# A change to a kernel

A Trainium2 kernel in Tile for eight cores. Each change is traced through the code before it is run; then its result is given, and at the end why.

## The inputs

From the reference program:

~~~python
D_MODEL = 2048
BATCH = 1
SEQ = 512
DEPTH = 1
CHUNK = 64
N_MIXERS = 2
N_RWKV = (DEPTH + N_MIXERS - 1) // N_MIXERS
N_MAMBA = DEPTH // N_MIXERS
RWKV_HEAD = 64
RWKV_HEADS = D_MODEL // RWKV_HEAD
LORA_DECAY = 96
LORA_ICLR = 96
LORA_VALUE = 64
LORA_GATE = 256
GN_EPS = 64e-5
SSM_INNER = 2 * D_MODEL
SSM_HEAD = 64
SSM_HEADS = SSM_INNER // SSM_HEAD
SSM_GROUPS = 8
SSM_HPG = SSM_HEADS // SSM_GROUPS
SSM_STATE = 128
SSM_CONV = 4
SSM_BC = SSM_GROUPS * SSM_STATE
SSM_CONV_DIM = SSM_INNER + 2 * SSM_BC
SSM_PROJ = SSM_INNER + SSM_CONV_DIM + SSM_HEADS
FFN_HIDDEN = 5504
FFN_CONV = 3
RMS_EPS = 1e-6
N_MOD = 6
kernel_name = "rwkv7_mamba2_convffn_sandwich_adaln_trunk"
~~~

The reference program's inputs, by name, type and shape, before any split over the cores:

~~~text
x: bfloat16 [1, 512, 2048]
c: bfloat16 [1, 2048]
ada_w: bfloat16 [2048, 12288]
ada_b: bfloat16 [12288]
ada_table: bfloat16 [1, 12288]
norm_mix_pre: bfloat16 [1, 2048]
norm_mix_post: bfloat16 [1, 2048]
norm_ffn_pre: bfloat16 [1, 2048]
norm_ffn_post: bfloat16 [1, 2048]
rwkv_mu: bfloat16 [1, 6, 2048]
rwkv_w_rkv: bfloat16 [1, 3, 2048, 2048]
rwkv_w0: bfloat16 [1, 2048]
rwkv_w1: bfloat16 [1, 2048, 96]
rwkv_w2: bfloat16 [1, 96, 2048]
rwkv_a0: bfloat16 [1, 2048]
rwkv_a1: bfloat16 [1, 2048, 96]
rwkv_a2: bfloat16 [1, 96, 2048]
rwkv_v0: bfloat16 [0, 2048]
rwkv_v1: bfloat16 [0, 2048, 64]
rwkv_v2: bfloat16 [0, 64, 2048]
rwkv_g1: bfloat16 [1, 2048, 256]
rwkv_g2: bfloat16 [1, 256, 2048]
rwkv_k_k: bfloat16 [1, 2048]
rwkv_k_a: bfloat16 [1, 2048]
rwkv_r_k: bfloat16 [1, 32, 64]
rwkv_ln_w: bfloat16 [1, 2048]
rwkv_ln_b: bfloat16 [1, 2048]
rwkv_w_o: bfloat16 [1, 2048, 2048]
ssm_w_in: bfloat16 [0, 2048, 10304]
ssm_conv_w: bfloat16 [0, 4, 6144]
ssm_conv_b: bfloat16 [0, 6144]
ssm_dt_bias: bfloat16 [0, 64]
ssm_a_log: bfloat16 [0, 64]
ssm_d: bfloat16 [0, 64]
ssm_norm: bfloat16 [0, 4096]
ssm_w_out: bfloat16 [0, 4096, 2048]
ffn_w_in: bfloat16 [1, 2048, 11008]
ffn_conv_w: bfloat16 [1, 3, 11008]
ffn_conv_b: bfloat16 [1, 11008]
ffn_w_out: bfloat16 [1, 5504, 2048]
~~~

## The kernel

This version passes the check below. Parts that the changes do not touch are left out, as marked.

~~~python
from contextlib import ExitStack
import ml_dtypes
import numpy as np
import concourse.bass as bass
from concourse import mybir
F = mybir.dt.float32
BF = mybir.dt.bfloat16
A = mybir.AluOpType
ACT = mybir.ActivationFunctionType
GROUPS = [list(range(8))]
ALL = ("core_a", "core_b", "hbm")
D = 2048
T = 512
EXPM05 = 0.6065306597126334
PSUM = bass.MemoryType.PSUM
# ... lines 16 to 38 left out
def _consts():
    bf = ml_dtypes.bfloat16
    p = np.arange(128)
    ident = np.eye(128, dtype=np.float32)
    same = (p[:, None] // 32) == (p[None, :] // 32)
# ... lines 44 to 46 left out
    ones_bd = ((p[:, None] // 64) == (p[None, :] // 64)).astype(np.float32)
# ... lines 48 to 56 left out
    cf = np.concatenate([low, up, id32, bd32, (p[:, None] // 8 == p[None, :] // 8) / float(D)], 1).astype(np.float32)
    sel = (p[None, :] % 8 == np.arange(8)[:, None]).astype(np.float32)
    return cb, cf, sel.astype(bf)
def kernel(tc, ins, outs):
    nc = tc.nc
    V, S, G, PE = nc.vector, nc.scalar, nc.gpsimd, nc.tensor
    out = outs[0]
    rid = nc.sync.partition_id()
# ... lines 65 to 67 left out
    sel_d = nc.inline_tensor(sel_np, name="cst_s")
    root = ExitStack()
    def pool(name, bufs=1, space=None, stack=root, side="left"):
        if space is None:
            return stack.enter_context(tc.tile_pool(name=name, bufs=bufs, side=side))
        return stack.enter_context(tc.tile_pool(name=name, bufs=bufs, space=space))
    with root:
        cp = pool("cst")
        cb = cp.tile([128, cb_np.shape[1]], BF, name="cb")
        cf = cp.tile([128, cf_np.shape[1]], F, name="cf")
        ident = cb[:, 0:128]
        m_k = cb[:, 128:512]
        ones_bd = cb[:, 512:640]
        mean_bd = cb[:, 640:768]
        id64 = cb[:, 768:832]
        cent_bd = cb[:, 832:960]
        low_bd = cb[:, 960:1088]
        sel_a, sel_b = cb[:, 1088:1144], cb[:, 1144:1200]
# ... lines 86 to 92 stand in the diff
        xr = cp.tile([128, 4, 256], BF, name="xr")
        frow = cp.tile([48, 128], BF, name="frow")
        st2 = cp.tile([128, 32], F, name="st2")
        crow = cp.tile([16, 128], BF, name="crow")
        nc.sync.dma_start(out=crow[:], in_=ins["c"].rearrange("o (k p) -> (o k) p", p=128))
        b20 = cp.tile([128, 4], F, name="b20")
        G.memset(b20[0:32, 3:4], 0.5)
        G.memset(b20[32:64, 3:4], 1.0)
        G.memset(b20[:, 0:1], 6.931471805599453)
        G.memset(b20[:, 1:2], 64e-5)
        G.memset(b20[:, 2:3], 1e-6)
        th = cp.tile([16, 128], F, name="th")
        S.activation(th[:], crow[:], ACT.Tanh, scale=0.5)
        ph = ExitStack()
        px = ExitStack()
        pps = ExitStack()
        pp = pool("prep", stack=pps)
        hp_ = pool("ph", stack=ph)
        xp = pool("px", stack=px, side="right")
        xs = [xp.tile([128, D], BF, name=f"x{tb}") for tb in range(4)]
# ... lines 113 to 122 left out
        ada_v = ins["ada_w"].rearrange("(k p) (j r c) -> r p k j c", p=128, j=6, r=8)
        bt = ins["ada_b"].rearrange("(j r c) -> r j c", j=6, r=8)
        tt_ = ins["ada_table"].rearrange("o (j r c) -> r o j c", j=6, r=8)
# ... lines 126 to 135 left out
        for tb in range(4):
# ... lines 137 to 175 left out
        cT = cp.tile([128, 16], BF, name="cT")
# ... lines 177 to 191 left out
        with tc.collective(replica_groups=GROUPS, shared_outs=[grow[:]], sems=1) as cc:
            inc = cc.remote_dma_broadcast_einops(
                grow[:], srow[:].rearrange("p j c -> p (j c)"), remote_sem=cc.sems[0], repeat="R p f -> S (R p) f")
            cc.wait_inc(cc.sems[0], inc, acquire=[grow[:]])
        for tb in range(4):
# ... lines 197 to 216 left out
        for k in range(16):
            pt = ps_t.tile([128, T], BF, name="pt")
            for tb in range(4):
                PE.transpose(pt[:, tb * 128 : (tb + 1) * 128], xs[tb][:, k * 128 : (k + 1) * 128], ident)
            if k % 8 not in (0, 3, 6):
                S.activation(hT[:, k, 8:520], pt[:], ACT.Identity, scale=g1T[:, 0, k : k + 1], bias=g1T[:, 1, k : k + 1])
            else:
                V.tensor_scalar(hT[:, k, 8:520], pt[:], g1T[:, 0, k : k + 1], g1T[:, 1, k : k + 1], op0=A.mult, op1=A.add)
            (G if k % 4 == 1 else V).tensor_tensor(xx[:, k, :], hT[:, k, 7:519], hT[:, k, 8:520], op=A.subtract)
            if k > 1:
                lora1(k - 2)
        PE.transpose(pst2[:, 128:142], vrow[96:110, :], ident[96:110, 96:110])
        V.tensor_copy(vT[:, 96:110], pst2[:, 128:142])
        w0T, a0T, kkT, kaT, lnw, lnb, rkT = (vT[:, 96 + 2 * i : 98 + 2 * i] for i in range(7))
        omka = cp.tile([128, 2], F, name="omka")
        V.tensor_scalar(omka[:], kaT, -1.0, 1.0, op0=A.mult, op1=A.add)
        S.activation(st2[:, 30:31], st[:, 7:8], ACT.Tanh)
        pa.close()
        lora1(14)
        lora1(15)
        px.close()
        ms = ExitStack()
        ms.enter_context(tc.manual_schedule(engines={mybir.EngineType.PE, mybir.EngineType.Activation, mybir.EngineType.DVE, mybir.EngineType.Pool}))
        S.activation(lab[:, 8:264], plo[:, 0:256], ACT.Copy)
        V.tensor_copy(lab[:, 264:520], plo[:, 256:512])
        ld = pp.tile([128, 2, T], F, name="ld", tag="ld")
        aT = pp.tile([128, 2, T], BF, name="aT")
        gT = pp.tile([128, 2, T], BF, name="gT")
        rT = pp.tile([128, 2, T], BF, name="rT")
        kT = pp.tile([128, 2, T], BF, name="kT")
        vvT = pp.tile([128, 2, T], BF, name="vvT")
        mp = pool("mix", bufs=6, stack=ph)
# ... lines 249 to 254 stand in the diff
        def big(name, dt=BF, p_=None):
            return (p_ or sp1).tile([128, 2, T], dt, name=name)
        kk0, sq = big("kk0"), big("sq")
        rn = sp1.tile([128, 2, T], F, name="rn")
        rnb = big("rnb")
        cs = big("cs", F)
        e1s = sp1.tile([128, 2, 16, 34], BF, name="e1s")
        G.memset(e1s[:, :, :, 0:2], 1.0)
# ... lines 263 to 269 left out
        def premix(j, m):
            pre[j, m] = mq.tile([128, 2, T], BF, name=f"q{j}{m}")
            for i in range(2):
                k = 2 * m + i
                S.activation(pre[j, m][:, i, :], xx[:, k, :], ACT.Copy, scale=muT[:, j, k : k + 1])
                done.add((j, k))
        t1s = {}
        def mix(j, m):
            t1 = pre.pop((j, m), None) or mp.tile([128, 2, T], BF, name="t1")
            for i in range(2):
                k = 2 * m + i
                if j == 1 and i and m > 1:
                    S.activation(t1[:, i, :], xx[:, k, :], ACT.Copy, scale=muT[:, j, k : k + 1])
# ... lines 283 to 285 left out
            (G if pool_ else V).tensor_tensor(t1[:], t1[:], hT[:, 2 * m : 2 * m + 2, 8:520], op=A.add)
            t1s[j, 2 * m], t1s[j, 2 * m + 1] = t1[:, 0, :], t1[:, 1, :]
        mixes = [(j, m) for j in (1, 0, 2) for m in range(8)]
        def ahead(n):
            while n > 0 and mixes:
                mix(*mixes.pop(0))
                n -= 1
        def project(j, dst, side=()):
            pr_ = [ps_r.tile([128, T], F, name=f"prk{c}") for c in range(2)]
            for k in range(16):
                for c in range(2):
                    PE.matmul(pr_[c][:], lhsT=w_rkv[:, j, k, c * 128 : (c + 1) * 128], rhs=t1s[j, k], start=(k == 0), stop=(k == 15))
                if k % 2:
                    ahead(1)
                for f in side[k : k + 1]:
                    f()
            for c in range(2):
                S.activation(dst[:, c, :], pr_[c][:], ACT.Copy)
        def s_zero():
# ... lines 305 to 310 stand in the diff
            S.activation(ld[:, c, :], pz[:], ACT.Sigmoid, bias=w0T[:, c : c + 1])
        def low_a(c):
            pz = ps_k.tile([128, T], F, name="pk")
            PE.matmul(pz[:], lhsT=a2[:, c * 128 : (c + 1) * 128], rhs=lga[:], start=True, stop=True)
            S.activation(aT[:, c, :], pz[:], ACT.Sigmoid, bias=a0T[:, c : c + 1])
        def low_g(c):
            cs_ = slice(c * 128, (c + 1) * 128)
            pz = ps_l.tile([128, T], F, name="pl")
            PE.matmul(pz[:], lhsT=g2[:, 0, cs_], rhs=lgg[:, 0, :], start=True, stop=False)
            PE.matmul(pz[:], lhsT=g2[:, 1, cs_], rhs=lgg[:, 1, :], start=False, stop=True)
            S.activation(gT[:, c, :], pz[:], ACT.Copy)
        def s_kk0():
            for c in range(2):
                V.tensor_scalar(kk0[:, c, :], kT[:, c, :], kkT[:, c : c + 1], None, op0=A.mult)
            S.activation(sq[:], kk0[:], ACT.Square)
        def s_norm():
            for c in range(2):
                pss = ps_k.tile([128, T], F, name="pk")
                PE.matmul(pss[:], lhsT=ones_bd, rhs=sq[:, c, :], start=True, stop=True)
                V.tensor_scalar(rn[:, c, :], pss[:], 1e-24, None, op0=A.max)
        def s_ln():
            S.activation(rnb[:], rn[:], ACT.Abs_reciprocal_sqrt)
        def s_cs(c):
            V.tensor_tensor_scan(cs[:, c, :], seg[:], ld[:, c, :], 0.0, op0=A.mult, op1=A.add)
        def s_exp(c):
            S.activation(e1[:, c], ch(cs[:, c, :]), ACT.Exp, scale=-EXPM05)
            S.activation(e2[:, c, :], cs[:, c, :], ACT.Exp, scale=EXPM05)
        def s_k2():
            for c in range(2):
                V.tensor_scalar(k2[:, c, :], aT[:, c, :], kaT[:, c : c + 1], omka[:, c : c + 1], op0=A.mult, op1=A.add)
# ... lines 341 to 351 left out
        def s_pw(tb):
            ts_ = slice(tb * 128, (tb + 1) * 128)
# ... lines 354 to 363 left out
        def seq(*fs):
            def run():
                for f in fs:
                    f()
# ... lines 368 to 379 left out
        lgw = hp_.tile([96, T], BF, name="lgw")
        lga = hp_.tile([96, T], BF, name="lga")
        lgg = hp_.tile([128, 2, T], BF, name="lgg")
        with tc.collective(replica_groups=GROUPS, shared_outs=[lgw[:], lga[:], lgg[:]], sems=3) as cc:
            inc = cc.remote_dma_broadcast_einops(lgw[:], lsd[44:56, :], remote_sem=cc.sems[0], repeat="R i t -> S (R i) t")
            cc.wait_inc(cc.sems[0], inc, acquire=[lgw[:]])
            inc = cc.remote_dma_broadcast_einops(lga[:], lsd[32:44, :], remote_sem=cc.sems[1], repeat="R i t -> S (R i) t")
            cc.wait_inc(cc.sems[1], inc, acquire=[lga[:]])
            inc = cc.remote_dma_broadcast_einops(lgg[:], lsd[0:32, :], remote_sem=cc.sems[2], repeat="R (h i) t -> S (R i) h t", sizes={"h": 2})
            cc.wait_inc(cc.sems[2], inc, acquire=[lgg[:]])
# ... lines 390 to 402 left out
        sp = pool("scan", stack=scs)
        pc_ = ExitStack()
        ps1 = pool("ps1", bufs=2, space=PSUM, stack=pc_)
        ps2 = pool("ps2", bufs=1, space=PSUM, stack=pc_)
        psl = pool("psl", bufs=5, space=PSUM, stack=pc_)
        pwa = sp.tile([128, 2, 16, 2, 128], BF, name="pwa", tag="pwa")
        pwb = sp.tile([128, 2, 16, 2, 128], BF, name="pwb", tag="pwb")
        pws = [pw0, pwa[:, 0], pwa[:, 1], pwb[:, 0], pwb[:, 1]]
        rh = big("rh", BF, sp)
        qz = sp.tile([128, 2, 2, T], BF, name="qz", tag="qz")
        mbd = sp.tile([128, 16, 2, 128], BF, name="mbd", tag="mbd")
        bp, kp = big("bp"), big("kp")
        rk = big("rk", BF, sp)
        pcs = sp1.tile([128, 2, 16], F, name="pcs")
        pcb = sp1.tile([128, 2, 16], BF, name="pcb")
        dp = sp.tile([128, 16, 2, 64], BF, name="dp", tag="dp")
        x0 = sp.tile([128, 4, 2, 2, 128], BF, name="x0", tag="x0")
        wu = sp.tile([128, 4, 2, 2, 128], BF, name="wu", tag="wu")
        lkr = sp.tile([128, 4, 2, 2, 384], BF, name="lkr", tag="lkr")
        tok = {nm: sp.tile([128, 4, 2, 128], BF, name="tk_" + nm) for nm in ("v", "b", "k")}
        def to_tokens(nm, srct):
# ... lines 424 to 427 left out
            if nm == "a":
                V.tensor_copy(x0[:, :, :, :, 0:64], pt[:].rearrange("p t c (q j) -> p t c q j", q=2))
            else:
                S.activation(tok[nm][:], pt[:], ACT.Copy, scale=-1.0 if nm == "b" else 1.0)
        def scores(tb):
            ts_ = slice(tb * 128, (tb + 1) * 128)
            for c in range(2):
                for par in range(2):
                    pk = ps1.tile([128, 384], F, name="p1")
                    PE.matmul(pk[:, 0:256], lhsT=kh[:, c, ts_], rhs=arz[:, par, c, tb].rearrange("p a i -> p (a i)"), start=True, stop=True)
                    PE.matmul(pk[:, 256:384], lhsT=bh[:, c, ts_], rhs=arz[:, par, c, tb, 1, :], start=True, stop=True)
                    V.tensor_tensor(lkr[:, tb, c, par, :], pk[:], m_k, op=A.mult)
        def lakv(tb):
            pv = ps1.tile([128, 2, 2, 64], F, name="p1")
            for c in range(2):
                for par in range(2):
                    PE.matmul(pv[:, c, par, :], lhsT=lkr[:, tb, c, par, 0:128], rhs=tok["v"][:, tb, c, 64 * par : 64 * par + 64], start=True, stop=True)
            S.activation(x0[:, tb, :, :, 64:128], pv[:], ACT.Copy)
        S.activation(pcs[:], cs[:, :, 31::32], ACT.Exp, scale=-EXPM05)
        V.tensor_copy(pcb[:], pcs[:])
        V.tensor_tensor(kh[:], k2[:], e2[:], op=A.mult)
        for c in range(2):
            V.tensor_tensor(ch(rh[:, c, :]), ch(rT[:, c, :]), e1[:, c], op=A.mult)
        for par in range(2):
            z = slice(64 * par, 64 * par + 64)
            for c in range(2):
                S.activation(arz[z, par, c, :, 1, :], rh[z, c, :].rearrange("p (t i) -> p t i", i=128), ACT.Copy)
        for c in range(2):
            pcbc = pcb[:, c, :].unsqueeze(2).broadcast_to([128, 16, 32])
# ... lines 457 to 462 stand in the diff
            G.memset(mbd[o, :, :, 64 * par : 64 * par + 64], 0.0)
        for c in range(2):
            G.tensor_tensor(
                dp[:, :, c, :], pcb[:, c, :].unsqueeze(2).broadcast_to([128, 16, 64]),
                id64.unsqueeze(1).broadcast_to([128, 16, 64]), op=A.mult)
        def extra(step, tb):
            n = 4 * step + tb
            if n == 0:
                to_tokens("v", vvT)
            elif n == 1:
                to_tokens("a", ah)
            elif 2 <= n < 6:
                scores(n - 2)
                lakv(n - 2)
            elif n == 8:
                to_tokens("b", bp)
            elif n == 9:
                to_tokens("k", kp)
# ... lines 481 to 487 stand in the diff
        def square(step, tb):
            cur = pws[step]
            nx = pws[step + 1]
            for f in range(2) if step < 3 else (1,):
                pn = psl.tile([128, 4, 128], F, name="pn")
                for h in range(4):
                    g = 4 * tb + h
                    PE.matmul(pn[:, h, :], lhsT=cur[:, g, 1 - f, :], rhs=cur[:, g, f, :], start=True, stop=True)
                evac(nx[:, 4 * tb : 4 * tb + 4, f, :], pn[:])
# ... lines 497 to 524 stand in the diff
        G.memset(frow[:], 0.0)
        cw = ins["ffn_conv_w"].rearrange("o t (s r c) -> r o t s c", s=2, r=8)
        cbv = ins["ffn_conv_b"].rearrange("o (s r c) -> r o s c", s=2, r=8)
        for s in range(2):
            for t in range(4):
                src = (cw[bass.ds(rid, 1), 0, t, s, :] if t < 3 else cbv[bass.ds(rid, 1), 0, s, :])
                r0 = (s * 4 + t) * 6
                nc.sync.dma_start(out=frow[r0 : r0 + 5, :], in_=src[:, 0:640].rearrange("o (k p) -> (o k) p", p=128))
                nc.sync.dma_start(out=frow[r0 + 5 : r0 + 6, 0:48], in_=src[:, 640:688])
        def load_w_in(q):
            ks = slice(4 * q, 4 * q + 4)
            for s in range(2):
# ... lines 537 to 559 stand in the diff
        pss_ = pool("pss", bufs=1, space=PSUM, stack=pg)
        ps4 = pool("ps4", bufs=1, space=PSUM, stack=pg)
        pf = ExitStack()
        psm = pool("psm", bufs=1, space=PSUM, stack=pf)
        pMN = psm.tile([128, 4, 2, 2, 2, 64], F, name="pMN")
# ... lines 565 to 575 stand in the diff
                            rs = slice(32 * cc_, 32 * cc_ + 32)
                            z = slice(64 * par, 64 * par + 64)
                            Bt = tok["b"][rs, tb, c, 64 * par : 64 * par + 64]
                            Kt = tok["k"][rs, tb, c, 64 * par : 64 * par + 64]
                            Vt = tok["v"][rs, tb, c, 64 * par : 64 * par + 64]
                            if op == 0:
                                PE.matmul(pMN[z, cc_, v, 0, c], lhsT=wu[rs, tb, c, par, 0:64], rhs=Bt, start=False, stop=False, skip_group_check=True)
                            elif op == 1:
# ... lines 584 to 599 stand in the diff
                z = slice(64 * par, 64 * par + 64)
# ... lines 601 to 695 stand in the diff
        yc2 = sp.tile([128, 2, T], BF, name="yc2", tag="x0")
        rsb = sp.tile([128, 2, T], BF, name="rsb", tag="wu")
        ybf = big("ybf", BF, sp)
        gn = ExitStack()
        gn.enter_context(tc.manual_schedule(engines={mybir.EngineType.PE, mybir.EngineType.Activation, mybir.EngineType.DVE}))
        S.activation(yb[:, 0, :], yps[0][:], ACT.Copy)
        V.tensor_copy(yb[:, 1, :], yps[1][:])
        pms = []
        for c in range(2):
            pm = ps5.tile([128, T], F, name="p5")
            PE.matmul(pm[:], lhsT=cent_bd, rhs=yb[:, c, :], start=True, stop=True)
            S.activation(yc2[:, c, :], pm[:], ACT.Square)
            V.tensor_copy(ybf[:, c, :], pm[:])
        for c in range(2):
            pm = ps5.tile([128, T], F, name="p5")
            PE.matmul(pm[:], lhsT=mean_bd, rhs=yc2[:, c, :], start=True, stop=True)
            S.activation(rsb[:, c, :], pm[:], ACT.Abs_reciprocal_sqrt, bias=b20[:, 1:2])
        for c in range(2):
            V.tensor_tensor(ybf[:, c, :], ybf[:, c, :], gT[:, c, :], op=A.mult)
        for c in range(2):
            V.tensor_tensor(yb[:, c, :], ybf[:, c, :], rsb[:, c, :], op=A.mult)
            V.tensor_tensor(yb[:, c, :], yb[:, c, :], rk[:, c, :], op=A.add)
        gn.close()
        pg.close()
        part = sp.tile([128, 4, D], BF, name="part", tag="pwb")
        rc = sp.tile([128, 4, 8, 256], BF, name="rc", tag="pwa")
        pho = ExitStack()
        pso = pool("pso", bufs=4, space=PSUM, stack=pho)
        psq = pool("psq", bufs=1, space=PSUM, stack=pho)
        uu = sp.tile([128, 4, 256], F, name="uu", tag="wu")
        junk2 = cp.tile([128, 256], BF, name="junk2")
# ... lines 727 to 751 left out
        def pair_h2(p):
            for tb in (2 * p, 2 * p + 1):
                V.scalar_tensor_tensor(xn2[:, tb, :], uu[:, tb, :], st2[:, 12 + tb : 13 + tb], gmb[:, 1, :], op0=A.mult, op1=A.add)
            for tb in (2 * p, 2 * p + 1):
                ph2 = psq.tile([128, 2, 128], BF, name=f"ph2{tb % 2}", tag=f"pacc{tb % 2}")
                for g in range(2):
                    PE.transpose(ph2[:, g, :], xn2[:, tb, 128 * g : 128 * g + 128], ident)
                dst = h2s[:, tb].rearrange("p (h g) q -> p g h q", g=2)
                src = ph2[:].rearrange("p g (q h) -> p g h q", h=8)
                if tb % 2:
                    S.activation(dst, src, ACT.Copy)
                else:
                    V.tensor_copy(dst, src)
        with tc.collective(replica_groups=GROUPS, shared_outs=[rc[:], h2a[:]], sems=8) as cc:
            def project_o(tb):
                for n in range(4):
                    po = pso.tile([128, 512], F, name="po")
                    for c in range(2):
                        PE.matmul(po[:], lhsT=piece(yb[:, c, :], tb), rhs=w_o[:, c, n * 512 : (n + 1) * 512], start=(c == 0), stop=(c == 1))
                    if n % 2:
                        S.activation(part[:, tb, n * 512 : (n + 1) * 512], po[:], ACT.Copy)
                    else:
                        V.tensor_copy(part[:, tb, n * 512 : (n + 1) * 512], po[:])
                inc = cc.remote_dma_broadcast_einops(
                    rc[:, tb], part[:, tb, :], remote_sem=cc.sems[tb],
                    rearrange="R (S p) (h c) -> S (p h) R c", sizes={"h": 8, "S": 8})
                cc.wait_inc(cc.sems[tb], inc, acquire=[rc[:, tb]])
            def send_h2(f):
                inc = cc.remote_dma_broadcast_einops(
                    h2a[:, f].rearrange("p r k t -> p r (k t)"), h2s[:, f].rearrange("p k t -> p (k t)"), remote_sem=cc.sems[4 + f], repeat="R p f -> S p R f")
                cc.wait_inc(cc.sems[4 + f], inc, acquire=[h2a[:, f]])
            with tc.manual_schedule():
# ... lines 784 to 790 stand in the diff
                pair_stat(0, 0)
                pair_res(0)
                acc_rows(2)
                pair_stat(0, 1)
                acc_rows(3)
                pair_h2(0)
                pair_stat(1, 0)
# ... lines 798 to 804 left out
        pho.close()
        V.tensor_copy(w_out[0:1, :, 0:1], h2a[0:1, 3, 7, 0:6, 0:1])
        nc.sync.dma_start(out=w_out[:, 0:5, :], in_=ins["ffn_w_out"][0, 0:640, :].rearrange("(k p) n -> p k n", p=128))
        nc.sync.dma_start(out=w_out[0:48, 5, :], in_=ins["ffn_w_out"][0, 640:688, :])
        ffs = ExitStack()
        fp = pool("ffn", bufs=2, stack=ffs)
        cvs = [pp.tile([128, 2, T], F, name="cv0", tag="ld"), sp.tile([128, 2, T], F, name="cv1", tag="x0")]
        tgs = sp.tile([128, 2, T], F, name="tg", tag="dp")
        pfi = ExitStack()
        psu = pool("psu", bufs=3, space=PSUM, stack=pfi)
        psv = pool("psv", bufs=4, space=PSUM, stack=pfi)
        psp = pool("psp", space=PSUM, stack=pfi)
        hid = sp.tile([128, 6, T], BF, name="hid", tag="mbd")
        def conv(ps, n, s, j):
            u = fp.tile([128, 528], BF, name=f"u{s}")
            G.memset(u[0:n, 0:16], 0.0)
            S.activation(u[0:n, 16:528], ps, ACT.Copy)
            o = cvs[s][:, j % 2]
            w = [fT[0:n, (s * 4 + t) * 6 + j : (s * 4 + t) * 6 + j + 1] for t in range(4)]
            V.tensor_scalar(o[0:n, :], u[0:n, 16:528], w[2], w[3], op0=A.mult, op1=A.add)
            V.scalar_tensor_tensor(o[0:n, :], u[0:n, 15:527], w[1], o[0:n, :], op0=A.mult, op1=A.add)
            V.scalar_tensor_tensor(o[0:n, :], u[0:n, 14:526], w[0], o[0:n, :], op0=A.mult, op1=A.add)
            return o
        for j in (0, 5, 1, 2, 3, 4):
# ... lines 829 to 833 left out
            pus = [psu.tile([128, T], F, name="pu") for _ in cols]
            for f in range(2) if j == 0 else (None,):
                for pu, (o, m) in zip(pus, cols):
                    for k in range(16):
                        dst, rhs = pu[0:m, :], h2a[:, :, :, k, :]
                        if f is not None:
                            dst, rhs = pu[0:m, 256 * f : 256 * f + 256], h2a[:, 2 * f : 2 * f + 2, :, k, :]
                        PE.matmul(
                            dst.rearrange("p (b r q) -> p b r q", r=8, q=16), lhsT=w_in[:, k, o : o + m], rhs=rhs,
                            start=(k == 0), stop=(k == 15), skip_group_check=True)
            gsrc = pus[0][0:n, :]
            vsrc = pus[1][0:n, :] if j < 5 else pus[0][64:112, :]
            cg = conv(gsrc, n, 0, j)
            cv = conv(vsrc, n, 1, j)
# ... lines 848 to 854 stand in the diff
        pr4 = psp.tile([128, 4], F, name="pr4")
        ov = out.rearrange("o (b r q) (h c) -> o b (q h) r c", b=4, r=8, h=8)
        def ffn_out(tb, mid=None, then=None):
            pvs = [psv.tile([128, 512], F, name="pv") for _ in range(4)]
            def mm(j, nq):
                n = 128 if j < 5 else 48
                PE.matmul(pvs[nq][:], lhsT=piece(hid[0:n, j, :], tb), rhs=w_out[0:n, j, nq * 512 : (nq + 1) * 512], start=(j == 0), stop=(j == 4))
            def evac_part(nq):
                if nq % 2:
                    S.activation(part[:, tb, nq * 512 : (nq + 1) * 512], pvs[nq][:], ACT.Copy)
                else:
                    V.tensor_copy(part[:, tb, nq * 512 : (nq + 1) * 512], pvs[nq][:])
# ... lines 867 to 870 left out
                        mm(j, nq)
            for nq in range(4):
                if tb > 0:
                    for j in order:
                        mm(j, nq)
                if nq == 0 and mid is not None:
                    rows_b(mid)
# ... lines 878 to 903 stand in the diff
        with tc.manual_schedule(engines={mybir.EngineType.PE, mybir.EngineType.Activation, mybir.EngineType.DVE}):
            ffn_out(0)
            S.activation(st2[:, 31:32], hid[:, 4, 0:1], ACT.Abs_reciprocal_sqrt, scale=0.0, bias=b20[:, 1:2])
            send([0], [])
            ffn_out(1)
            rows_a(0)
            ffn_out(2, 0, lambda: send([1], [0]))
# ... lines 911 to 918 left out
        pfi.close()
        ffs.close()
        scs.close()
        pps.close()
~~~

## The check

Each version is built for the chip and then run in the instruction-level simulator with its race detector on. The run must end, and the outputs must be finite and agree with the reference within bounds. A version can fail by a data race, a semaphore race, a deadlock, NaN or inf, wrong values, a read of memory that it has not written, or a refusal by the build. The simulator fills memory that was never written with NaN and refuses most reads of bytes that still belong to an earlier tile. Tile gives a tile its slot at its first write; tiles of one tag take their slots in the order in which the code first writes them, while other ready work may be reordered; a deadlock over slots is found when the kernel is built.

## Change 1, to the kernel above

~~~diff
--- before.py
+++ after.py
@@ -86,7 +86,7 @@
         low, up, id32 = cf[:, 0:32], cf[:, 32:64], cf[:, 64:96]
         bd32 = cf[:, 96:224]
         pairm = cf[:, 224:352]
-        seg = cp.tile([128, T], F, name="seg")
+        seg = cp.tile([128, T], BF, name="seg")
         G.memset(seg[:], 1.0)
         G.memset(seg[:, 0::32], 0.0)
         sel = cp.tile([8, 128], BF, name="sel")
@@ -249,6 +249,14 @@
         mq = pool("mixq", bufs=1, stack=ph)
         ps_r = pool("ps_r", bufs=2, space=PSUM, stack=pb)
         ps_k = pool("ps_k", bufs=2, space=PSUM, stack=pb)
+        elp = pool("early", side="right")
+        zz = elp.tile([128, 8, D], BF, name="zz")
+        zf = zz[:].rearrange("p a n -> p (a n)").rearrange("p (h k j c) -> p h k j c", h=2, k=16, j=2)
+        ats = [zf[:, 0], zf[:, 1]]
+        w_o, w_out = zz[:, 0:2, :], zz[:, 2:8, :]
+        adab2 = elp.tile([1, 4, 256], BF, name="adab2")
+        adat2 = elp.tile([1, 4, 256], BF, name="adat2")
+        nrow2 = elp.tile([1, 3, 256], BF, name="nrow2")
         scs1 = ExitStack()
         sp1 = pool("scan1", stack=scs1, side="right")
         arz = sp1.tile([128, 2, 2, 4, 2, 128], BF, name="arz")
@@ -305,6 +313,16 @@
             for par in range(2):
                 o = slice(64 * (1 - par), 64 * (1 - par) + 64)
                 G.memset(arz[o, par], 0.0)
+            for hf in range(2):
+                G.tensor_copy(ats[hf][0:1, 0:16:4, :, 0:1], lgw[0:1, 0:8].rearrange("p (k j c) -> p k j c", k=4, j=2))
+            nc.sync.dma_start(out=adab2[:], in_=bt[bass.ds(rid, 1), 2:6, :])
+            nc.sync.dma_start(out=adat2[:], in_=tt_[bass.ds(rid, 1), :, 2:6, :].squeeze(0))
+            for i, n in enumerate(["norm_mix_post", "norm_ffn_pre", "norm_ffn_post"]):
+                nc.sync.dma_start(out=nrow2[:, i, :], in_=ins[n][:, :])
+            for hf in range(2):
+                for q in range(4):
+                    for j in range(2):
+                        nc.sync.dma_start(out=ats[hf][:, 4 * q : 4 * q + 4, j, :], in_=ada_v[bass.ds(rid, 1), :, 4 * q : 4 * q + 4, 2 + 2 * hf + j, :].squeeze(0))
         def low_w(c):
             pz = ps_l.tile([128, T], F, name="pl")
             PE.matmul(pz[:], lhsT=w2[:, c * 128 : (c + 1) * 128], rhs=lgw[:], start=True, stop=True)
@@ -457,6 +475,8 @@
             for d_, s_ in ((bp, bh), (kp, kh)):
                 G.tensor_tensor(d_[:, c, :].rearrange("p (n i) -> p n i", i=32), s_[:, c, :].rearrange("p (n i) -> p n i", i=32), pcbc, op=A.mult)
         G.tensor_tensor(rk[:], rT[:], k2[:], op=A.mult)
+        for c in range(2):
+            G.tensor_scalar(rk[:, c, :], rk[:, c, :], rkT[:, c : c + 1], None, op0=A.mult)
         for par in range(2):
             o = slice(64 * (1 - par), 64 * (1 - par) + 64)
             G.memset(qz[o, par], 0.0)
@@ -481,7 +501,7 @@
         nev = [0]
         def evac(dst, src):
             nev[0] += 1
-            if nev[0] % 7:
+            if nev[0] % 5:
                 S.activation(dst, src, ACT.Copy)
             else:
                 V.tensor_copy(dst, src)
@@ -497,28 +517,69 @@
         def apply(step, tb):
             src, dst = (x0, wu) if step % 2 == 0 else (wu, x0)
             px_ = psl.tile([128, 4, 128], F, name="pn")
+            on_act = step > 1 and tb % 2 == 1
+            if on_act:
+                PE.matmul(px_[:], lhsT=ident, rhs=src[:, tb].rearrange("p c q x -> p (c q) x"), start=True, stop=False, skip_group_check=True)
             for h in range(4):
-                PE.matmul(px_[:, h, :], lhsT=pws[step][:, 4 * tb + h, 1, :], rhs=src[:, tb, h // 2, h % 2, :], start=True, stop=True)
-            V.tensor_tensor(dst[:, tb].rearrange("p c q x -> p (c q) x"), px_[:], src[:, tb].rearrange("p c q x -> p (c q) x"), op=A.add)
+                PE.matmul(px_[:, h, :], lhsT=pws[step][:, 4 * tb + h, 1, :], rhs=src[:, tb, h // 2, h % 2, :], start=not on_act, stop=True, skip_group_check=on_act)
+            if on_act:
+                S.activation(dst[:, tb].rearrange("p c q x -> p (c q) x"), px_[:], ACT.Copy)
+            else:
+                V.tensor_tensor(dst[:, tb].rearrange("p c q x -> p (c q) x"), px_[:], src[:, tb].rearrange("p c q x -> p (c q) x"), op=A.add)
+        gst = {}
+        badd2 = pp.tile([1, 4, 256], F, name="badd2", tag="ld")
+        grow2 = cp.tile([8, 1024], F, name="grow2")
+        grow2b = cp.tile([8, 1024], BF, name="grow2b")
+        def late_gemv(k0, n):
+            for i in range(k0, min(k0 + n, 32)):
+                hf, k = i // 16, i % 16
+                if k == 0:
+                    gst["ps"] = ps2.tile([1, 512], F, name="g2ps", tag="p2")
+                PE.matmul(gst["ps"][:], lhsT=cT[:, k : k + 1], rhs=ats[hf][:, k, :, :].rearrange("p j c -> p (j c)"), start=(k == 0), stop=(k == 15))
+                if k == 15:
+                    sl = slice(2 * hf, 2 * hf + 2)
+                    G.tensor_tensor(badd2[:, sl, :], adab2[:, sl, :], adat2[:, sl, :], op=A.add)
+                    V.tensor_tensor(badd2[:, sl, :], gst["ps"][:].rearrange("p (j c) -> p j c", j=2), badd2[:, sl, :], op=A.add)
+        def late_post():
+            V.scalar_tensor_tensor(badd2[:, 2, :], badd2[:, 2, :], 1.0, nrow2[:, 1, :], op0=A.add, op1=A.mult)
+            G.tensor_tensor(badd2[:, 0, :], badd2[:, 0, :], nrow2[:, 0, :], op=A.mult)
+            G.tensor_tensor(badd2[:, 3, :], badd2[:, 3, :], nrow2[:, 2, :], op=A.mult)
+            with tc.collective(replica_groups=GROUPS, shared_outs=[grow2[:]], sems=1) as cc:
+                inc = cc.remote_dma_broadcast_einops(
+                    grow2[:], badd2[:].rearrange("p j c -> p (j c)"), remote_sem=cc.sems[0], repeat="R p f -> S (R p) f")
+                cc.wait_inc(cc.sems[0], inc, acquire=[grow2[:]])
+            G.tensor_copy(grow2b[:], grow2[:])
+        def bonus(c):
+            pm = ps2.tile([128, T], F, name="pbon", tag="p2")
+            PE.matmul(pm[:], lhsT=ones_bd, rhs=rk[:, c, :], start=True, stop=True)
+            S.activation(rk[:, c, :], pm[:], ACT.Copy)
+            G.tensor_tensor(rk[:, c, :], rk[:, c, :], vvT[:, c, :], op=A.mult)
+            G.tensor_scalar(rk[:, c, :], rk[:, c, :], lnb[:, c : c + 1], None, op0=A.add)
+            G.tensor_tensor(rk[:, c, :], rk[:, c, :], gT[:, c, :], op=A.mult)
+            G.tensor_scalar(gT[:, c, :], gT[:, c, :], lnw[:, c : c + 1], None, op0=A.mult)
         for step in range(4):
             for tb in range(4):
                 square(step, tb)
                 extra(step, tb)
                 if step > 1:
                     apply(step - 2, tb)
+                late_gemv(8 * step + 2 * tb, 2)
+        late_post()
+        nc.sync.dma_start(out=w_o, in_=ins["rwkv_w_o"][0].rearrange("(k p) n -> p k n", p=128))
+        nc.sync.dma_start(out=sel[:], in_=sel_d[:])
+        bonus(0)
+        bonus(1)
+        scs1.close()
+        ms = ExitStack()
+        ms.enter_context(tc.manual_schedule(engines={mybir.EngineType.PE, mybir.EngineType.Activation, mybir.EngineType.DVE}))
         for step in range(2, 5):
             for tb in range(4):
                 apply(step, tb)
-        scs1.close()
         pc_.close()
         wip = pool("w_in", side="right")
-        w_o = wip.tile([128, 2, D], BF, name="w_o")
-        w_out = wip.tile([128, 6, D], BF, name="w_out")
         w_in = wip.tile([128, 16, 1392], BF, name="w_in")
         G.memset(w_in[:, :, 1328:1344], 0.0)
         wiv = ins["ffn_w_in"][0].rearrange("(k p) (s r c) -> r p k s c", p=128, s=2, r=8)
-        nc.sync.dma_start(out=w_o[:], in_=ins["rwkv_w_o"][0].rearrange("(k p) n -> p k n", p=128))
-        nc.sync.dma_start(out=sel[:], in_=sel_d[:])
         xrv = ins["x"].rearrange("o (b r q) (h c) -> r o b (q h) c", b=4, r=8, h=8)
         for b in range(4):
             nc.sync.dma_start(out=xr[:, b, :], in_=xrv[bass.ds(rid, 1), 0, b].squeeze(0))
@@ -537,23 +598,7 @@
                 src = wiv[bass.ds(rid, 1), :, ks, s, :].squeeze(0)
                 nc.sync.dma_start(out=w_in[:, ks, 640 * s : 640 * s + 640], in_=src[:, :, 0:640])
                 nc.sync.dma_start(out=w_in[:, ks, 1280 + 64 * s : 1328 + 64 * s], in_=src[:, :, 640:688])
-        load_w_in(0)
-        adab2 = pp.tile([1, 4, 256], BF, name="adab2", tag="kT")
-        adat2 = pp.tile([1, 4, 256], BF, name="adat2", tag="rT")
-        nrow2 = pp.tile([1, 3, 256], BF, name="nrow2", tag="aT")
-        badd2 = pp.tile([1, 4, 256], F, name="badd2", tag="ld")
-        srow2 = sp.tile([1, 4, 256], F, name="srow2", tag="x0")
-        ats = [sp.tile([128, 16, 2, 256], BF, name=f"at{h}", tag=("pwa", "pwb")[h]) for h in range(2)]
-        nc.sync.dma_start(out=adab2[:], in_=bt[bass.ds(rid, 1), 2:6, :])
-        nc.sync.dma_start(out=adat2[:], in_=tt_[bass.ds(rid, 1), :, 2:6, :].squeeze(0))
-        for i, n in enumerate(["norm_mix_post", "norm_ffn_pre", "norm_ffn_post"]):
-            nc.sync.dma_start(out=nrow2[:, i, :], in_=ins[n][:, :])
-        grow2 = cp.tile([8, 1024], F, name="grow2")
-        for hf in range(2):
-            for q in range(4):
-                for j in range(2):
-                    nc.sync.dma_start(out=ats[hf][:, 4 * q : 4 * q + 4, j, :], in_=ada_v[bass.ds(rid, 1), :, 4 * q : 4 * q + 4, 2 + 2 * hf + j, :].squeeze(0))
-        for q in range(1, 4):
+        for q in range(4):
             load_w_in(q)
         pg = ExitStack()
         psy = pool("psy", bufs=1, space=PSUM, stack=pg)
@@ -565,11 +610,12 @@
         nt = sp.tile([128, 4, 4, 2, 64], BF, name="nt", tag="nt")
         def chunk_maps(tb):
             v = tb % 2
-            for cc_ in range(4):
-                for par in range(2):
-                    z = slice(64 * par, 64 * par + 64)
-                    PE.matmul(pMN[z, cc_, v, 0], lhsT=ident[z, z], rhs=dp[z, 4 * tb + cc_, :, :], start=True, stop=False, skip_group_check=True)
-            for c in range(2):
+            def diag():
+                for cc_ in range(4):
+                    for par in range(2):
+                        z = slice(64 * par, 64 * par + 64)
+                        PE.matmul(pMN[z, cc_, v, 0], lhsT=ident[z, z], rhs=dp[z, 4 * tb + cc_, :, :], start=True, stop=False, skip_group_check=True)
+            def outer(c):
                 for op in range(3):
                     for par in range(2):
                         for cc_ in range(4):
@@ -584,16 +630,18 @@
                                 PE.matmul(pMN[z, cc_, v, 1, c], lhsT=Bt, rhs=wu[rs, tb, c, par, 64:128], start=False, stop=False, skip_group_check=True)
                             else:
                                 PE.matmul(pMN[z, cc_, v, 1, c], lhsT=Kt, rhs=Vt, start=False, stop=(c == 1), skip_group_check=True)
-            for par in range(2):
-                z = slice(64 * par, 64 * par + 64)
-                dst = mbd[z, 4 * tb : 4 * tb + 4, :, 64 * par : 64 * par + 64]
-                if par:
-                    S.activation(dst, pMN[z, :, v, 0], ACT.Copy)
-                else:
-                    V.tensor_copy(dst, pMN[z, :, v, 0])
-            S.activation(nt[:, tb], pMN[:, :, v, 1], ACT.Copy)
+            def evac_maps():
+                for par in range(2):
+                    z = slice(64 * par, 64 * par + 64)
+                    dst = mbd[z, 4 * tb : 4 * tb + 4, :, 64 * par : 64 * par + 64]
+                    if par or tb:
+                        S.activation(dst, pMN[z, :, v, 0], ACT.Copy)
+                    else:
+                        V.tensor_copy(dst, pMN[z, :, v, 0])
+                S.activation(nt[:, tb], pMN[:, :, v, 1], ACT.Copy)
+            return [(0.43, diag), (0.3, lambda: outer(0)), (0.3, lambda: (outer(1), evac_maps()))]
         yps = [psy.tile([128, T], F, name=f"y{c}") for c in range(2)]
-        sal = sp.tile([128, 16, 2, 64], BF, name="sal", tag="dp")
+        sal = sp.tile([128, 16, 2, 64], BF, name="sal", tag="pwa")
         def y_local(c, tb):
             ts_ = slice(tb * 128, (tb + 1) * 128)
             for par in range(2):
@@ -601,95 +649,72 @@
                 PE.matmul(yps[c][z, ts_], lhsT=wu[:, tb, c, par, 64:128], rhs=lkr[:, tb, c, par, 256:384], start=(tb == 0), stop=False, skip_group_check=True)
                 PE.matmul(yps[c][z, ts_], lhsT=tok["v"][:, tb, c, 64 * par : 64 * par + 64], rhs=lkr[:, tb, c, par, 128:256], start=False, stop=False, skip_group_check=True)
         def q_map(c):
-            pq = ps4.tile([128, T], F, name="p3")
-            for par in range(2):
-                z = slice(64 * par, 64 * par + 64)
-                PE.matmul(pq[z, :], lhsT=ident[z, z], rhs=rh[z, c, :], start=True, stop=False, skip_group_check=True)
-            for tb in range(4):
-                ts_ = slice(tb * 128, (tb + 1) * 128)
+            def first():
+                pq = ps4.tile([128, T], F, name="p3", tag="p3")
+                qst[c] = pq
                 for par in range(2):
                     z = slice(64 * par, 64 * par + 64)
-                    PE.matmul(pq[z, ts_], lhsT=wu[:, tb, c, par, 0:64], rhs=lkr[:, tb, c, par, 256:384], start=False, stop=(tb == 3), skip_group_check=True)
-            for par in range(2):
-                z = slice(64 * par, 64 * par + 64)
-                S.activation(qz[z, par, c, :], pq[z, :], ACT.Copy)
-        def bonus(c):
-            pm = ps4.tile([128, T], F, name="p3")
-            PE.matmul(pm[:], lhsT=ones_bd, rhs=rk[:, c, :], start=True, stop=True)
-            V.tensor_tensor(rk[:, c, :], pm[:], vvT[:, c, :], op=A.mult)
-            V.tensor_scalar(rk[:, c, :], rk[:, c, :], lnb[:, c : c + 1], None, op0=A.add)
-            V.tensor_tensor(rk[:, c, :], rk[:, c, :], gT[:, c, :], op=A.mult)
-            V.tensor_scalar(gT[:, c, :], gT[:, c, :], lnw[:, c : c + 1], None, op0=A.mult)
+                    PE.matmul(pq[z, :], lhsT=ident[z, z], rhs=rh[z, c, :], start=True, stop=False, skip_group_check=True)
+            def second():
+                pq = qst[c]
+                for tb in range(4):
+                    ts_ = slice(tb * 128, (tb + 1) * 128)
+                    for par in range(2):
+                        z = slice(64 * par, 64 * par + 64)
+                        PE.matmul(pq[z, ts_], lhsT=wu[:, tb, c, par, 0:64], rhs=lkr[:, tb, c, par, 256:384], start=False, stop=(tb == 3), skip_group_check=True)
+                for par in range(2):
+                    z = slice(64 * par, 64 * par + 64)
+                    S.activation(qz[z, par, c, :], pq[z, :], ACT.Copy)
+            return [(0.43, first), (0.43, second)]
+        qst = {}
         def y_state(ci):
             us = slice(ci * 32, ci * 32 + 32)
             for c in range(2):
                 for par in range(2):
                     PE.matmul(yps[c][64 * par : 64 * par + 64, us], lhsT=sal[:, ci, c, :], rhs=qz[:, par, c, us], start=False, stop=(ci == 15), skip_group_check=True)
-        gst = {}
-        def late_gemv(k0, n):
-            for i in range(k0, min(k0 + n, 32)):
-                hf, k = i // 16, i % 16
-                if k == 0:
-                    gst["ps"] = ps4.tile([1, 512], F, name="g2ps", tag="p3")
-                PE.matmul(gst["ps"][:], lhsT=cT[:, k : k + 1], rhs=ats[hf][:, k, :, :].rearrange("p j c -> p (j c)"), start=(k == 0), stop=(k == 15))
-                if k == 15:
-                    sl = slice(2 * hf, 2 * hf + 2)
-                    G.tensor_tensor(badd2[:, sl, :], adab2[:, sl, :], adat2[:, sl, :], op=A.add)
-                    V.tensor_tensor(badd2[:, sl, :], gst["ps"][:].rearrange("p (j c) -> p j c", j=2), badd2[:, sl, :], op=A.add)
-        def late_post():
-            G.tensor_tensor(srow2[:, 0, :], badd2[:, 0, :], nrow2[:, 0, :], op=A.mult)
-            G.tensor_copy(srow2[:, 1, :], badd2[:, 1, :])
-            G.tensor_tensor(srow2[:, 2, :], badd2[:, 2, :], nrow2[:, 1, :], op=A.mult)
-            G.tensor_tensor(srow2[:, 2, :], srow2[:, 2, :], nrow2[:, 1, :], op=A.add)
-            G.tensor_tensor(srow2[:, 3, :], badd2[:, 3, :], nrow2[:, 2, :], op=A.mult)
-            with tc.collective(replica_groups=GROUPS, shared_outs=[grow2[:]], sems=1) as cc:
-                inc = cc.remote_dma_broadcast_einops(
-                    grow2[:], srow2[:].rearrange("p j c -> p (j c)"), remote_sem=cc.sems[0], repeat="R p f -> S (R p) f")
-                cc.wait_inc(cc.sems[0], inc, acquire=[grow2[:]])
-        grow2b = cp.tile([8, 1024], BF, name="grow2b")
         gmb = cp.tile([128, 4, 256], BF, name="gmb")
         fT = cp.tile([128, 48], F, name="fT")
-        def late_rows(ps):
-            V.tensor_copy(grow2b[:], grow2[:])
-            for i in range(2):
-                po = ps.tile([128, 512], F, name="pacc0", tag="pacc0")
+        def late_row(i):
+            def run():
+                po = ps4.tile([128, 512], F, name=f"ro{i}", tag="p3")
                 PE.matmul(po[:], lhsT=sel[:], rhs=grow2b[:, 512 * i : 512 * i + 512], start=True, stop=True)
                 S.activation(gmb[:, 2 * i : 2 * i + 2, :], po[:].rearrange("p (a c) -> p a c", a=2), ACT.Copy)
-            pf_ = ps.tile([128, 48], BF, name="pacc1", tag="pacc1")
+            return [(0.43, run)]
+        def late_cols():
+            pf_ = ps4.tile([128, 48], BF, name="ro2", tag="p3")
             PE.transpose(pf_[:], frow[:], ident[0:48, 0:48])
-            V.tensor_copy(fT[:], pf_[:])
-        for c in range(2):
-            V.tensor_scalar(rk[:, c, :], rk[:, c, :], rkT[:, c : c + 1], None, op0=A.mult)
-        chunk_maps(0)
-        bonus(0)
-        chunk_maps(1)
-        bonus(1)
+            S.activation(fT[:], pf_[:], ACT.Copy)
+            S.activation(st2[64:128, 31:32], qz[64:128, 1, 1, 511:512], ACT.Abs_reciprocal_sqrt, scale=0.0, bias=b20[64:128, 1:2])
+        def yl(c, tb):
+            return [(0.22, lambda: y_local(c, tb))]
+        for _, f in chunk_maps(0):
+            f()
+        todo = (chunk_maps(1) + yl(0, 0) + yl(1, 0) + chunk_maps(2) + q_map(0) + chunk_maps(3) + q_map(1)
+                + yl(0, 1) + yl(1, 1) + yl(0, 2) + yl(1, 2) + yl(0, 3) + yl(1, 3) + late_row(0) + late_row(1) + [(0.1, late_cols)])
+        nxt = [1]
         for ci in range(16):
             tb, cc_ = ci // 4, ci % 4
             if ci == 0:
                 V.tensor_copy(sal[:, 1], nt[:, 0, 0])
             elif ci < 15:
-                pS = pss_.tile([128, 2, 64], F, name="pS")
+                pS = pss_.tile([128, 2, 64], F, name="pS", tag="pS")
                 for c in range(2):
                     PE.matmul(pS[:, c, :], lhsT=mbd[:, ci, c, :], rhs=sal[:, ci, c, :], start=True, stop=True)
                 V.tensor_tensor(sal[:, ci + 1], pS[:], nt[:, tb, cc_], op=A.add)
-            if ci in (2, 4):
-                chunk_maps(2 if ci == 2 else 3)
-            if ci in (2, 3, 4, 5):
-                late_gemv(4 * (ci - 2), 4)
-            if 5 < ci < 14:
-                late_gemv(16 + 2 * (ci - 6), 2)
-            if ci == 13:
-                late_post()
-                q_map(0)
-                q_map(1)
-                S.activation(st2[64:128, 31:32], qz[64:128, 1, 1, 511:512], ACT.Abs_reciprocal_sqrt, scale=0.0, bias=b20[64:128, 1:2])
-            if 4 <= ci < 12:
-                y_local((ci - 4) // 4, (ci - 4) % 4)
-            if ci >= 14:
-                for k in range(7 * (ci - 14) + 1, 7 * (ci - 14) + 8):
-                    y_state(k)
+            budget = 0.5 if ci else 1.0
+            while todo and budget > 0:
+                cost, f = todo.pop(0)
+                f()
+                budget -= cost
+            if not todo:
+                for _ in range(3 if ci < 14 else 15):
+                    if nxt[0] <= min(ci, 14):
+                        y_state(nxt[0])
+                        nxt[0] += 1
+        for k in range(nxt[0], 15):
+            y_state(k)
         y_state(15)
+        ms.close()
         pf.close()
         ps5 = pool("ps5", bufs=4, space=PSUM, stack=pg)
         yb = big("yb", BF, sp)
@@ -784,7 +809,6 @@
                 project_o(0)
                 project_o(1)
                 project_o(2)
-                late_rows(psq)
                 acc_rows(0)
                 project_o(3)
                 acc_rows(1)
@@ -848,7 +872,8 @@
             tg = tgs[:, j % 2]
             S.activation(tg[0:n, :], cg[0:n, :], ACT.Silu)
             V.tensor_tensor(hid[0:n, j, :], tg[0:n, :], cv[0:n, :], op=A.mult)
-        fr = [fp.tile([128, 256], BF, name=f"fr{i}", bufs=1) for i in range(4)]
+        fr_ = pp.tile([128, 4, 256], BF, name="fr", tag="aT")
+        fr = [fr_[:, i] for i in range(4)]
         fin = sp.tile([128, 4, 8, 256], BF, name="fin", tag="pwa")
         xo_ = sp.tile([128, 4, 256], BF, name="xo", tag="nt")
         xo = [xo_[:, i] for i in range(4)]
@@ -878,26 +903,26 @@
                     then()
                 evac_part(nq)
         def send(sc, gs):
-            outs_ = [fr[t][:] for t in sc] + [fin[:, t] for t in gs]
+            outs_ = [fr[t] for t in sc] + [fin[:, t] for t in gs]
             with tc.collective(replica_groups=GROUPS, shared_outs=outs_, shared_ins=[part[:, t, :] for t in sc], sems=len(outs_)) as cc:
                 inc = {}
                 for i, t in enumerate(sc):
                     inc[i] = cc.remote_dma_broadcast_einops(
-                        fr[t][:], part[:, t, :], remote_sem=cc.sems[i],
+                        fr[t], part[:, t, :], remote_sem=cc.sems[i],
                         reduce="R (S p) (h c) -> S (p h) c", sizes={"h": 8, "S": 8}, op=A.add)
                 for i, t in enumerate(gs):
                     i += len(sc)
                     inc[i] = cc.remote_dma_broadcast_einops(fin[:, t], xo[t], remote_sem=cc.sems[i], repeat="R p f -> S p R f")
                 for i, t in enumerate(sc):
-                    cc.wait_inc(cc.sems[i], inc[i], acquire=[fr[t][:]], acquire_for_writing=[part[:, t, :]])
+                    cc.wait_inc(cc.sems[i], inc[i], acquire=[fr[t]], acquire_for_writing=[part[:, t, :]])
                 for i, t in enumerate(gs):
                     i += len(sc)
                     cc.wait_inc(cc.sems[i], inc[i], acquire=[fin[:, t]])
             for t in gs:
                 nc.sync.dma_start(out=ov[0, t], in_=fin[:, t])
         def rows_a(tb):
-            S.activation(junk2[:], fr[tb][:], ACT.Square, accum_out=st2[:, 16 + tb : 17 + tb])
-            V.tensor_tensor(uu[:, tb, :], fr[tb][:], gmb[:, 3, :], op=A.mult)
+            S.activation(junk2[:], fr[tb], ACT.Square, accum_out=st2[:, 16 + tb : 17 + tb])
+            V.tensor_tensor(uu[:, tb, :], fr[tb], gmb[:, 3, :], op=A.mult)
         def rows_b(tb):
             rstd(st2[:, 20 + tb : 21 + tb], st2[:, 16 + tb : 17 + tb], pr4[:, tb : tb + 1])
             V.scalar_tensor_tensor(xo[tb], uu[:, tb, :], st2[:, 20 + tb : 21 + tb], x1[:, tb, :], op0=A.mult, op1=A.add)
~~~

### Trace

1. The hunks in order.
 - `seg` goes from F to BF.
 - New pool `elp` (side right, on `root`): `zz` [128, 8, 2048] BF = 32768 B per partition, views `ats`, `w_o`, `w_out`, and three one-row tiles.
 - `s_zero` gains two Pool copies from `lgw` into `ats`, plus the late adaLN loads.
 - `rk` is scaled by `rkT` on Pool. `evac` alternates by 5.
 - `apply` gets an ACT form. `late_gemv`, `late_post` and `bonus` move forward, `late_gemv` and `bonus` onto PSUM tag `p2`. `badd2` keeps tag `ld`; `srow2` goes.
 - A new `ms` orders PE, ACT and DVE. `w_o`/`w_out` leave `wip`.
 - `chunk_maps` and `q_map` become lists of pieces drawn by a budget; `sal` moves from tag `dp` to `pwa`. `late_rows` splits over `p3`.
 - `fr` becomes one tile under tag `aT`.

2. `seg` holds only 1.0 and 0.0, exact in BF. The scan's other input and output stay F, and VectorE computes in fp32, so the values do not move.

3. Is pool nesting kept? `elp` opens after `px.close()` and before `sp1`, both on the right. `scs1.close()` pops `sp1`, then `wip` opens above `elp`. The order is last in, first out. `elp` adds about 37.5 KiB during the mix phase, against 1 KiB saved on `seg`. The omitted pools prevent a total.

4. Shapes of the views. 8·2048 = 16384 = 2·16·2·256, so `ats[hf]` is [128, 16, 2, 256]. The gate destination `[0:1, 0:16:4, :, 0:1]` is [1, 4, 2, 1], and `lgw[0:1, 0:8]` split with k=4, j=2 is also [1, 4, 2, 1]. Each of the eight loads covers four k and one j, so it overlaps one gate element. Two halves, four q and two j cover every element the gemv reads.

5. Does `s_zero` run after `lgw` exists? Its call stands in left-out lines, so the printed code does not settle it. The collective writing `lgw` acquires it with `wait_inc`, so a later copy is ordered.

6. `w_o = zz[:, 0:2, :]` is flat 0..4095, inside `ats[0]`. Can its DMA overwrite gemv weights? Both are accesses of tile `zz`, and the `w_o` load is written after `late_post()`, so a write-after-read dependency follows from tracked access history. `w_out` covers 4096..16383, the rest of `ats[0]` and all of `ats[1]`; its writes come after `pho.close()` and carry the same dependency. For j=5 only 48 rows of `w_out` are read, and 48 are loaded.

7. The gemv trips. At step 0, tb 0, k0=0 handles i=0,1; step 1, tb 3 handles 14,15 and closes half 0; step 2, tb 0 handles 16,17 and opens half 1; step 3, tb 3 handles 30,31. All 32 run. `badd2` is written at k=15 in both halves, Pool first and then DVE, covering rows 0:2 and 2:4.

8. Could tag `p2` deadlock? `ps1` takes 2 banks, `ps2` 1 and `psl` 5, which is 8. `g2ps` holds its slot from step 0 tb 0 to step 1 tb 3, while `extra` at n=1 calls `to_tokens("a")`, whose tile is in omitted lines and may share the slot. The later tile would then wait for gemv k=15, which needs `cT`, `ats`, `adab2`, `adat2` and `badd2`, none of them produced by `to_tokens`. That is a cycle only if PE or DVE must issue in written order.

9. Is this region still under the first `ms`? The old code wrote `sal` (tag `dp`) at ci=0 while `chunk_maps(2)` read `dp` at ci=2, behind the ci=1 matmul that reads `sal`. Fixed PE order would have locked that passing version, so the first manual schedule is closed by then. The new `ms` opens after both `bonus` calls. The gemv may therefore go ahead of the transposes, and the cycle does not form. Whether the omitted tile is tagged `p2`, keeping eight banks, is not shown.

10. `late_post`: row 2 becomes (b+1)·n, equal to the old b·n + n. Rows 0 and 3 are multiplied in place and row 1 stays. The same four rows are broadcast. `badd2` reuses `ld` after its scan reads, and `cv0` follows later.

11. `apply` on ACT: the identity matmul has `start=True` over all 512 columns of one bank, then four matmuls of 128 columns have `start=False`. The Trainium skill's PSUM page says a matmul without first_mm adds where the bit is set, and here every bit is set. ACT then copies src plus product, so the sum agrees with the DVE form.

12. `bonus`: PSUM is read by ACT only; Pool then works on SBUF tiles `rk`, `vvT` and `gT`, which keeps to the rule that GpSimd cannot touch PSUM. `rk` was scaled by `rkT` earlier. The extra BF rounding is small. `gT` is scaled by `lnw` after its use in `rk`, as the old order had it.

13. The recurrence under fixed order. Now `sal` in `dp` would lock, but it sits in `pwa`, whose readers (`apply` steps 1, 2 and the squares) all precede. Budget: ci=0 does all of map 1 (1.0−0.43−0.3−0.3). ci=1 does two `y_local` and diag 2. ci=2 ends map 2. ci=3 does `q_map(0)`. ci=4 does diag 3 and outer 0. ci=5 ends map 3 and begins `q_map(1)`; ci=6 ends it. ci=9 empties the list with `late_cols`. Maps 1, 2 and 3 are needed at ci 4, 8 and 12, so each is ready.

14. Does splitting `chunk_maps` disturb accumulation? The diag `start=True` clears bits of bank cc_ for both v slots. Between diag 3 and its last outer there is no other diag. Map v was evacuated before the next diag on that bank, and clearing leaves data intact. The v,1 part starts on clear bits and overwrites.

15. `yps`: `y_local(c, 0)` starts each bank at ci=1, and all other `y_local` are issued by ci=8. `y_state` begins at ci=9 with k ≤ min(ci, 14), and `sal[:, k]` is written at iteration k−1. The tail loop picks up any remaining k up to 14, then 15. `sal[:, 0]` is never read. `qz` is complete at ci=6.

16. `p3` with one buffer: `q_map(0)`, `q_map(1)`, `ro0`, `ro1` and `ro2` follow one another, each evacuated by ACT before the next. Banks in `pg` and `pf`: 2+1+1+4 = 8. `ps5` takes the four freed by `pf`. `grow2b`, `sel` and `frow` all have writers before `late_row`/`late_cols`.

17. `fr_` is 2048 B, as `aT` is. The collectives acquire disjoint `fr[t]` slices, and `rows_a(0)` reads only slice 0 while slice 1 is sent.

18. No fault follows from the printed lines. The riskiest access is `g2ps` on the single `p2` slot across two token transposes; `late_gemv` reading only `cT` and `ats`, outside the fixed schedule, closes it. Open points remain in space during the mix phase, the hidden `s_zero` call and the hidden `p2` tag. The forecast is a pass.

Verdict before the run: it passes the check (chance of passing: 73 in 100).

### Result

The version passed the check.

## Why change 1 passed

A near version deadlocked:

~~~text
concourse.bass_interp.DeadlockException: Deadlock detected!
Tile u0_2210 (needed by I-2211, InstMemset from kernel.py::844) is waiting for a slot of tag 'u0' (without tag= or offset=, a tile's tag is its name) of pool 'ffn' (bufs=2); all of that tag's slots are held by u0_2131, u0_2162.
Tile u1_2216 (needed by I-2217, InstMemset from kernel.py::844) is waiting for a slot of tag 'u1' (without tag= or offset=, a tile's tag is its name) of pool 'ffn' (bufs=2); all of that tag's slots are held by u1_2137, u1_2168.
[cut]
~~~

From that version to this one:

~~~diff
--- before.py
+++ after.py
@@ -642,5 +642,5 @@
             return [(0.43, diag), (0.3, lambda: outer(0)), (0.3, lambda: (outer(1), evac_maps()))]
         yps = [psy.tile([128, T], F, name=f"y{c}") for c in range(2)]
-        sal = sp.tile([128, 16, 2, 64], BF, name="sal", tag="dp")
+        sal = sp.tile([128, 16, 2, 64], BF, name="sal", tag="pwa")
         def y_local(c, tb):
             ts_ = slice(tb * 128, (tb + 1) * 128)
~~~

The place most easily broken is the slot of `sal`. The new `ms` fixes the written order of PE, ACT and DVE over the recurrence. A tile gets a reused slot only once the old tile's readers are done.

Under `tag="dp"`, DVE's first write, `V.tensor_copy(sal[:, 1], nt[:, 0, 0])`, needs every reader of `dp` finished. The diag matmuls of maps 2 and 3 read `dp`, and they are drawn from `todo` at ci=1 and ci=4. In PE order the ci=1 matmul with `rhs=sal[:, ci, c, :]` stands ahead of both, and it waits for that DVE copy: a cycle.

With `tag="pwa"` the old readers are squares and `apply` steps 1 and 2, all written before the recurrence, so fixed order lets them finish.

The near version differs only in that tag and deadlocked in the build. The message names `u0` and `u1` of `ffn`, tiles of the later `conv`, and is cut. They are likely victims: Pool's memsets stand outside the ordered engines and ran ahead, while the earlier `u` tiles waited for stalled ACT and DVE. The pair on `dp` is not printed. The unchanged kernel also used `dp`, protected by having no manual order printed there, so the diags could go first. That a tile takes its slot at its first write comes from the check's text, the fixed order from the code.

On a chip. No chip run of this version is shown, and a pass in the simulator leaves that open.

The trace in hindsight. The forecast was right. Step 13 decided it: "`sal` in `dp` would lock, but it sits in `pwa`", with its budget by ci recounting correctly; step 9 gave the cycle. Step 18 is false in "The riskiest access is `g2ps`": the near run puts the risk at the slot of `sal`. It is also false in "reading only `cT` and `ats`": at k=15 `late_gemv` also reads `adab2`, `adat2` and `badd2`. Step 4 miscounts in "Each of the eight loads": two halves, four q and two j make sixteen loads, eight for each half; its conclusion stands, since each of the sixteen overlaps one gate element. The pass settles, for this check, the open doubts on space (step 3), the hidden `s_zero` call (step 5) and the hidden `p2` tag (steps 8 and 9). Those steps rested on left-out lines; step 9 inferred the close of the first `ms`.

To carry over. When a manual schedule is put around code whose tile takes over the slot of an old tile of its tag, check that every reader of that old tile stands before the new tile's first write in the fixed order, and not behind an instruction that needs the new tile.
